# A change to a kernel

A Trainium2 kernel in raw Bass. Each change is traced through the code before it is run; then its result is given, and at the end why.

## The inputs

From the reference program:

~~~python
D_MODEL = 2048
BATCH = 1
SEQ = 256
DEPTH = 1
D_MIX = D_MODEL
D_CONF = D_MIX // 2
D_SC = D_MIX - D_CONF
CONF_KERNEL = 31
SC_KERNEL = 3
D_IN_PROJ = 2 * D_CONF + 3 * D_SC
PEER_HEADS = 8
N_KEYS = 128
N_EXPERTS = N_KEYS * N_KEYS
D_KEY = 256
D_HALF = D_KEY // 2
TOPK_HALF = 16
TOPK = 16
TOKEN_BLOCK = 128
LN_EPS = 1e-5
DEEPNORM_ALPHA = (2.0 * DEPTH) ** 0.25
DEEPNORM_BETA = (8.0 * DEPTH) ** -0.25
kernel_name = 'hybrid_conformer_shortconv_peer_layer'
_drawn_inputs = setup_inputs
def setup_inputs(seed: int = 0) -> dict:
    key = jax.random.key(seed)
    ks = jax.random.split(key, 20)
    f32 = jnp.float32
    L = DEPTH
    def nrm(k, shape, scale):
        return jax.random.normal(k, shape, f32) * scale
    return {
        'x': jax.random.normal(ks[0], (BATCH, SEQ, D_MODEL), f32),
        'w_in': nrm(ks[1], (L, D_MODEL, D_IN_PROJ), D_MODEL ** -0.5),
        'b_in': nrm(ks[2], (L, D_IN_PROJ), 0.02),
        'conf_conv_w': nrm(ks[3], (L, CONF_KERNEL, D_CONF), CONF_KERNEL ** -0.5),
        'conf_conv_b': nrm(ks[4], (L, D_CONF), 0.02),
        'conf_ln_g': 1.0 + nrm(ks[5], (L, D_CONF), 0.02),
        'conf_ln_b': nrm(ks[6], (L, D_CONF), 0.02),
        'sc_conv_w': nrm(ks[7], (L, SC_KERNEL, D_SC), SC_KERNEL ** -0.5),
        'sc_conv_b': nrm(ks[8], (L, D_SC), 0.02),
        'w_out': nrm(ks[9], (L, D_MIX, D_MODEL), D_MIX ** -0.5 * DEEPNORM_BETA),
        'b_out': nrm(ks[10], (L, D_MODEL), 0.02),
        'ln1_g': 1.0 + nrm(ks[11], (L, D_MODEL), 0.02),
        'ln1_b': nrm(ks[12], (L, D_MODEL), 0.02),
        'w_q': nrm(ks[13], (L, D_MODEL, PEER_HEADS * D_KEY), D_MODEL ** -0.5),
        'sub_keys': nrm(ks[14], (L, PEER_HEADS, 2, N_KEYS, D_HALF), D_HALF ** -0.5),
        'peer_u': nrm(ks[15], (L, N_EXPERTS, D_MODEL), D_MODEL ** -0.5),
        'peer_v': nrm(ks[16], (L, N_EXPERTS, D_MODEL), DEEPNORM_BETA),
        'ln2_g': 1.0 + nrm(ks[17], (L, D_MODEL), 0.02),
        'ln2_b': nrm(ks[18], (L, D_MODEL), 0.02),
    }
def setup_inputs(seed=0):
    import zlib
    import numpy as np
    out = dict(_drawn_inputs(seed))
    spreads = {}
    factors = {'conf_ln_g': 2.901, 'conf_ln_b': 3.508, 'sc_conv_b': 2.734, 'ln2_g': 2.826, 'ln2_b': 2.842}
    for name, (base, spread) in spreads.items():
        noise = np.random.default_rng([zlib.crc32(name.encode()), seed]).standard_normal(out[name].shape)
        drawn = base * np.exp(spread * noise) if base else spread * noise
        out[name] = __import__('jax').numpy.asarray(drawn.astype(out[name].dtype))
    for name, factor in factors.items():
        out[name] = (out[name] * factor).astype(out[name].dtype)
    return out
~~~

## The kernel

This version passes the check below. Parts that the changes do not touch are left out, as marked.

~~~python
import concourse.bass as bass
from concourse import mybir
from contextlib import ExitStack
P = 128
T = 256
TB = T // P
D = 2048
KT = D // P
HALF = KT // 2
CONF_TILES = 8
SC_TILES = 8
TAPS = 31
SC_TAPS = 3
HEADS = 8
TOPK = 16
N_KEYS = 128
DCH = 512
NCH = D // DCH
GROUP = 4
GROUPS = N_KEYS // GROUP
QUARTER = 32
GROUPS_Q = QUARTER // GROUP
BATCH = 8
PARTS = 3
ALPHA = 2.0 ** 0.25
EPS = 1e-5
RAW = 4
SPLIT = 4
LEAD = 3
HLEAD = LEAD + 1
AHEAD = 6
UP_FIRST = 12
UP_LOOPS = 6
UP_BATCHES = 3
U_CONF = 0
U_SC = U_CONF + 2 * 2 * CONF_TILES
U_OUT = U_SC + 3 * 2 * SC_TILES
U_Q = U_OUT + NCH * HALF
U_PRE = U_Q + 2 * 2 * HEADS
U_MAIN = U_PRE + AHEAD * GROUP * 2
STEP = 4
GSTEP = GROUP * STEP
U_TAIL = U_MAIN + (GROUPS - AHEAD) * GSTEP
U_END = U_TAIL + AHEAD * 2 * GROUP
PC_B = 0
PC_CW = PC_B + 2 * CONF_TILES + 3 * SC_TILES
PC_CB = PC_CW + CONF_TILES * TAPS
PC_LG = PC_CB + CONF_TILES
PC_LB = PC_LG + CONF_TILES
PC_SW = PC_LB + CONF_TILES
PC_SB = PC_SW + SC_TILES * SC_TAPS
PC_END = PC_SB + SC_TILES
def build(nc, x_t, x_nat, w_in, w_out, w_q, u_w, v_w, params, sub_keys, b_out, ln1_g, ln1_b, ln2_g, ln2_b, out):
# ... lines 54 to 57 left out
    ALU = mybir.AluOpType
    ACT = mybir.ActivationFunctionType
    AX = mybir.AxisListType
    ds = bass.ds
    ctx = ExitStack()
    with ctx:
        def sb(name, shape, dt, where=ctx):
            return where.enter_context(nc.sbuf_tensor(name, shape, dt))
        def sem(name):
            return ctx.enter_context(nc.semaphore(name))
# ... lines 68 to 73 left out
        iota = sb("iota", [P, P], f32)
# ... lines 75 to 108 left out
        route = ExitStack()
# ... lines 110 to 114 left out
        hidx = [sb(f"hidx{i}", [P, TB, TOPK], u32, route) for i in range(2)]
        cv = sb("cv", [P, TB, TOPK], f32, route)
        cidx = sb("cidx", [P, TB, TOPK], u32, route)
        hidx_f = sb("hidx_f", [P, TB, 2 * HEADS, TOPK], f32, route)
        tv = sb("tv", [P, TB, HEADS, TOPK], f32, route)
        tci = sb("tci", [P, TB, HEADS, TOPK], u32, route)
        tab_u = sb("tab_u", [P, 2, TB, HEADS, TOPK], u32, route)
        tab_f = sb("tab_f", [P, 2, TB, HEADS, TOPK], f32, route)
        eq = [sb(f"eq{i}", [P, HEADS, TOPK, TOPK], f32, route) for i in range(2)]
        sel = sb("sel", [P, 3, TB, HEADS, TOPK], f32, route)
        ssum = sb("ssum", [P, TB, HEADS], f32, route)
        route.close()
# ... lines 127 to 129 left out
        bank = [ctx.enter_context(nc.psum_tensor(f"bank{i}", [P, DCH], f32)) for i in range(8)]
# ... lines 131 to 144 left out
        iota_done = sem("iota_done")
# ... lines 146 to 171 left out
        x1lo_done = sem("x1lo_done")
# ... lines 173 to 175 left out
        rt = sem("rt")
# ... lines 177 to 195 left out
        out_done = sem("out_done")
        block = ctx.enter_context(nc.Block())
        PER_HEAD = 2 * 11 + 2 + 12
        def place(m):
            q = m // (T // BATCH) if isinstance(m, int) else 0
            return QUARTER * q, BATCH * m - T * q
        def wait_lo(engine, u, slot_u):
            engine.wait_ge(lo_odd if slot_u % 2 else lo_even, u + (1 if slot_u % 2 else 2))
        @block.sync
        def _(sp):
            def load(slot, src, u=None):
                if u is not None:
                    wait_lo(sp, u - RAW, slot)
                sp.dma_start(raw[:, slot, :], src).then_inc(raw_in[slot], 16)
            def load_x(c):
                sp.dma_start(xt_raw[:, 4 * c:4 * c + 4, :], x_t[:, 4 * c:4 * c + 4, :]).then_inc(xt_in[c], 16)
# ... lines 212 to 219 left out
            def stream(src, base, first, end):
                with sp.Fori(first // RAW, end // RAW) as i:
                    for s in range(RAW):
                        load(s, src[RAW * i + s], base + RAW * i + s)
            stream(w_in, 0, RAW, 4 * RAW)
            sp.dma_start(acc[:, :, :], x_nat.rearrange("(b p) d -> p b d", p=P)).then_inc(xn_in, 16)
            stream(w_in, 0, 4 * RAW, 7 * RAW)
            sp.dma_start(bo[:, :], b_out.to_broadcast([P, D])).then_inc(bo_in, 16)
            stream(w_in, 0, 7 * RAW, 10 * RAW)
            sp.dma_start(keys[:, :], sub_keys).then_inc(keys_in, 16)
            stream(w_in, 0, 10 * RAW, U_OUT)
            stream(w_out, U_OUT, 0, U_Q - U_OUT)
            for dst, src in ((ln_g, ln1_g), (ln_b, ln1_b)):
                sp.dma_start(dst, src.to_broadcast([P, D])).then_inc(ln1_in, 16)
            stream(w_q, U_Q, 0, U_PRE - U_Q)
            stream(u_w, U_PRE, 0, U_MAIN - U_PRE)
# ... lines 236 to 243 left out
            for dst, src in ((ln2g, ln2_g), (ln2b, ln2_b)):
                sp.dma_start(dst, src.to_broadcast([P, D])).then_inc(ln2_in, 16)
            for d in range(NCH):
                for b in range(TB):
# ... lines 248 to 252 left out
        def _(pool):
            nc.gpsimd.iota(iota[:, :], [[1, P]], base=0, channel_multiplier=0,
                           allow_small_or_imprecise_dtypes=True).then_inc(iota_done, 1)
            pool.wait_ge(iota_done, 1)
            nc.gpsimd.tensor_copy(iota_t[:, :, :], iota[:, :].unsqueeze(2).to_broadcast([P, P, BATCH]))\
                .then_inc(iota_done, 1)
            nc.gpsimd.memset(ident[:, :], 0.0).then_inc(pool_done, 1)
            nc.gpsimd.memset(ones[:, :], 1.0 / (CONF_TILES * P)).then_inc(pool_done, 1)
# ... lines 261 to 271 left out
        def _(act):
            act.dma_start(prm[:, :], params).then_inc(prm_in, 16)
            def hi(u, slot_u):
                act.wait_ge(raw_in[slot_u % RAW], 16 // RAW * (u - slot_u % RAW) + 16)
                if not isinstance(u, int) or u >= SPLIT:
                    act.wait_ge(used, USED0 + u - (SPLIT - 1))
                nc.scalar.activation(w_hi[slot_u % SPLIT][:, :], raw[:, slot_u % RAW, :], ACT.Copy).then_inc(hi_done, 1)
            def x_hi(c):
                act.wait_ge(xt_in[c], 16)
                nc.scalar.activation(xt_hi[:, 4 * c:4 * c + 4, :], xt_raw[:, 4 * c:4 * c + 4, :],
                                     ACT.Copy).then_inc(xhi_done, 1)
# ... lines 283 to 319 left out
            def stream_hi(first, n):
                for u in range(first, first + n):
                    hi(u, u)
# ... lines 323 to 347 left out
            with act.Fori(0, HEADS // 2) as i:
                for b in range(4):
# ... lines 350 to 355 left out
                    hi(u + HLEAD + 1, U_Q + 2 * b + HLEAD + 1)
            def gelu(c, bank_no, u_next, again=True):
                act.wait_ge(used, USED0 + u_next)
                if again:
                    act.wait_ge(clo_done, c - AHEAD * GROUP + 1)
                nc.scalar.activation(stash[:, ds(c % (AHEAD * GROUP), 1), :].rearrange("p a t -> p (a t)"),
                                     bank[bank_no][:, 0:T], ACT.Gelu).then_inc(gelu_done, 1)
            def gates_out(m, slot, t0, b):
                act.wait_ge(g_done, m + 1)
                nc.scalar.activation(gates[:, ds(slot, QUARTER), ds(t0, BATCH)].rearrange("p e t -> p t e"),
                                     bank[2 + b][:, :].rearrange("p (t w e) -> p t w e", w=2, e=QUARTER)[:, :, 0, :],
                                     ACT.Copy).then_inc(gates_up, 1)
            def coef_hi(c, r, j):
                act.wait_ge(cf_done, c + 1)
                nc.scalar.activation(c_hi[r][:, j, :],
                                     stash[:, ds(c % (AHEAD * GROUP), 1), :].rearrange("p a t -> p (a t)"),
                                     ACT.Copy).then_inc(chi_done, 1)
            for c in range(UP_FIRST):
                stream_hi(U_PRE + 2 * c + HLEAD, 2)
                if c == 3:
                    act.wait_ge(rt_exp_in, 1)
                    nc.scalar.activation(sel[:, 2], sel[:, 2], ACT.Exp).then_inc(rt_exp, 1)
                gelu(c, c % 2, U_PRE + 2 * c + 2, False)
            act.wait_ge(sel_tr, 1)
            nc.scalar.activation(gate_t[:, 0, :], bank[5][:, 0:T], ACT.Copy).then_inc(tabs_copied, 1)
            def up_pair(i):
                u = U_PRE + 2 * UP_FIRST + 4 * i
                ur = U_PRE + 2 * UP_FIRST
                for b in range(2):
                    m = 2 * UP_BATCHES * i + UP_BATCHES * b
                    for s in range(2):
                        hi(u + 2 * b + HLEAD + s, ur + 2 * b + HLEAD + s)
                    for r in range(UP_BATCHES):
                        gates_out(m + r, *place(m + r), (b * UP_BATCHES + r) % 2)
                    gelu(UP_FIRST + 2 * i + b, b, u + 2 * b + 2, False)
            with act.Fori(0, UP_LOOPS - 1) as i:
                up_pair(i)
            up_pair(UP_LOOPS - 1)
            for c in range(GROUP):
                coef_hi(c, 0, c)
            def group(g, par, ups, builds):
                for j in range(GROUP):
                    if ups:
                        u, ur = U_MAIN + GSTEP * g + STEP * j, U_MAIN + STEP * j
                    else:
                        u, ur = U_TAIL + 2 * GROUP * (g - GROUPS + AHEAD) + 2 * j, U_TAIL + 2 * j
                    if not (isinstance(g, int) and g == GROUPS - 1):
                        coef_hi(GROUP * (g + 1) + j, (par + 1) % 2, j)
                    n = STEP if ups else 2
                    for s in range(n):
                        if s == n - 1 and builds:
                            m = GROUP * (g + 1) + j + T // BATCH
                            gates_out(m, QUARTER * (((g + 1) // GROUPS_Q + 1) % 2),
                                      BATCH * (GROUP * ((g + 1) % GROUPS_Q) + j), j % 2)
                        if not (isinstance(u, int) and u + HLEAD + s >= U_END):
                            hi(u + HLEAD + s, ur + HLEAD + s)
                    if ups:
                        gelu(GROUP * (g + AHEAD) + j, j % 2, u + STEP)
# ... lines 414 to 428 left out
        def _(dve):
            tt = nc.vector.tensor_tensor
            ts = nc.vector.tensor_scalar
            stt = nc.vector.scalar_tensor_tensor
            def lo(u, slot_u):
                if slot_u % 2 == 0:
                    dve.wait_ge(hi_done, u + 1)
                    tt(w_lo[slot_u % SPLIT][:, :], raw[:, slot_u % RAW, :], w_hi[slot_u % SPLIT][:, :].bitcast(f32),
                       ALU.subtract).then_inc(lo_even, 2)
            def stream_lo(first, n):
                for u in range(first, first + n):
                    lo(u, u)
# ... lines 441 to 443 left out
            def x_lo(c):
                dve.wait_ge(xhi_done, c + 1)
                tt(xt_lo[:, 4 * c:4 * c + 4, :], xt_raw[:, 4 * c:4 * c + 4, :],
                   xt_hi[:, 4 * c:4 * c + 4, :].bitcast(f32), ALU.subtract).then_inc(xlo_done, 1)
# ... lines 448 to 453 left out
            def tap(t, k, first_wait):
                a = apad[:, ds(t, 1), k:k + T]
                w = prm[:, ds(PC_CW + TAPS * t + k, 1)]
                s = cacc[:, k % 2, ds(t, 1), :]
                dve.wait_ge(taps_done, TAPS0 + first_wait)
                if k == 0:
                    i = ts(s, a, w, prm[:, ds(PC_CB + t, 1)], ALU.mult, ALU.add)
                elif k == 1:
                    i = ts(s, a, w, None, ALU.mult)
                else:
                    i = stt(s, a, w, s, ALU.mult, ALU.add)
                i.then_inc(taps_done, 1)
            def layer_norm(count, g, b_, done):
                n = [count]
                def link(ins):
                    n[0] += 1
                    ins.then_inc(ln_chain, 1)
# ... lines 471 to 478 left out
                def centre(d, b):
                    sl = slice(d * DCH, (d + 1) * DCH)
                    link(stt(acc[:, b, sl], acc[:, b, sl], mv[:, b, 0:1], g[:, sl], ALU.subtract, ALU.mult))
                    return n[0]
# ... lines 483 to 487 left out
                for k, (d, b) in enumerate(chunks):
# ... lines 489 to 491 left out
                    dve.wait_ge(ln_chain, max(ready[k], r))
                    stt(acc[:, b, sl], acc[:, b, sl], rstd[:, b, :], b_[:, sl], ALU.mult, ALU.add).then_inc(done, 1)
                    if done is x1_done and k >= 2:
                        x1_lo(k - 2)
# ... lines 496 to 498 left out
            def x1_lo(n):
                k4, b = 4 * (n // TB), n % TB
                dve.wait_ge(x1hi_done, n + 1)
                tt(xt_lo[:, k4:k4 + 4, b * P:(b + 1) * P], bank[n][:, :].rearrange("p (k t) -> p k t", t=P),
                   xt_hi[:, k4:k4 + 4, b * P:(b + 1) * P].bitcast(f32), ALU.subtract).then_inc(x1lo_done, 1)
            H1 = 14
            stream_lo(U_CONF + LEAD, 4)
            with dve.Fori(0, CONF_TILES // 2) as i:
                for b in range(2):
# ... lines 508 to 510 left out
                    stt(apad[:, ds(t, 1), TAPS - 1:TAPS - 1 + T].rearrange("p a t -> p (a t)"), bank[b][:, 0:T],
                        prm[:, ds(PC_B + 2 * t, 1)], sig[:, b, :], ALU.add, ALU.mult).then_inc(glu_done, 1)
                    dve.wait_ge(glu_done, GLU0 + t + 1)
                    for s in range(4):
# ... lines 515 to 519 left out
            for b in range(TB):
                stt(acc[:, b, :], acc[:, b, :], ALPHA, bo[:, :], ALU.mult, ALU.add).then_inc(xres_done, 1)
                stream_lo(U_SC + LEAD + 4 + b, 1)
            T1 = H1 * CONF_TILES
            H2 = TAPS - H1
            LO_AT = (1, 4, 7, 10, 13, H2 - 1)
            MIX_AT = 9
# ... lines 527 to 559 left out
            dve.wait_ge(taps_done, TAPS0 + T1 + H2 * CONF_TILES)
            tt(cacc[:, 0, :, :], cacc[:, 0, :, :], cacc[:, 1, :, :], ALU.add).then_inc(cconv_done, 1)
            stream_lo(o + 6, 3)
            dve.wait_ge(mean_done, 1)
# ... lines 564 to 572 left out
            tt(cacc[:, 0, :, :], cacc[:, 0, :, :], lnt[:, 0, :].unsqueeze(1).to_broadcast([P, CONF_TILES, T]),
               ALU.mult).then_inc(cnorm_done, 1)
            stream_lo(o + 13, 1)
            for h in range(2):
# ... lines 577 to 581 left out
            for d in range(NCH):
# ... lines 583 to 586 left out
                for b in range(TB):
                    sl = acc[:, b, d * DCH:(d + 1) * DCH]
                    tt(sl, y_banks[d][b][:, :], sl, ALU.add).then_inc(ln_chain, 1)
                for b in range(TB):
                    dve.wait_ge(ln_chain, 2 * TB * d + b + 1)
# ... lines 592 to 596 left out
            NEG = -3.0e38
            def top16(src, rest, v, idx, first):
                steps = [
                    lambda b: nc.vector.max(v(b, 0), src(b)),
                    lambda b: nc.vector.max_index(idx(b, 0), v(b, 0), src(b)),
                    lambda b: nc.vector.match_replace(rest(b), v(b, 0), src(b), NEG),
                    lambda b: nc.vector.max(v(b, 1), rest(b)),
                    lambda b: nc.vector.max_index(idx(b, 1), v(b, 1), rest(b)),
                ]
                needs = [None, 0, 0, 2, 3]
                for n, step in enumerate(steps):
                    for b in range(TB):
                        if needs[n] is not None:
                            dve.wait_ge(rt, first + 2 * needs[n] + b + 1)
                            dve.nop(nofuse=True)
                        step(b).then_inc(rt, 1)
            dve.wait_ge(iota_done, 2)
            dve.wait_ge(x1lo_done, 8)
            nc.vector.memset(ssum[:, :, :], 0.0).then_inc(rt, PER_HEAD)
            with dve.Fori(0, HEADS // 2) as i:
                for b4 in range(4):
                    u = U_Q + 8 * i + 2 * b4 + LEAD
                    t = 4 * i + b4
                    h = 2 * i + b4 // 2
                    r0 = PER_HEAD * (h + 1) + 11 * (b4 % 2)
                    for s in range(2):
                        lo(u + s, U_Q + 2 * b4 + LEAD + s)
                    dve.wait_ge(s_ready, SC0 + t + 1)
                    dve.nop(nofuse=True)
                    top16(lambda b: bank[2 + b4 % 2][:, b * P:(b + 1) * P],
                          lambda b: srest[:, b, :],
                          lambda b, e: hv[b4 % 2][:, b, 8 * e:8 * e + 8],
                          lambda b, e: hidx[b4 % 2][:, b, 8 * e:8 * e + 8], r0)
                    dve.wait_ge(rt, r0 + 10)
                    nc.vector.tensor_copy(hidx_f[:, :, ds(t, 1), :].rearrange("p b a k -> p b (a k)"),
                                          hidx[b4 % 2][:, :, :]).then_inc(rt, 1)
                    if b4 % 2:
                        r1 = PER_HEAD * (h + 1) + 22
                        dve.wait_ge(rt, r1)
                        for b in range(TB):
                            tt(cand[:, b, :, :],
                               hv[0][:, b, :].unsqueeze(2).to_broadcast([P, TOPK, TOPK]),
                               hv[1][:, b, :].unsqueeze(1).to_broadcast([P, TOPK, TOPK]), ALU.add).then_inc(rt, 1)
                        dve.wait_ge(rt, r1 + 2)
                        dve.nop(nofuse=True)
                        top16(lambda b: cand[:, b, :, :].rearrange("p a k -> p (a k)"),
                              lambda b: crest[:, b, :],
                              lambda b, e: cv[:, b, 8 * e:8 * e + 8],
                              lambda b, e: cidx[:, b, 8 * e:8 * e + 8], r1 + 2)
                        dve.wait_ge(rt, r1 + 12)
                        nc.vector.tensor_copy(tv[:, :, ds(h, 1), :].rearrange("p b a k -> p b (a k)"),
                                              cv[:, :, :]).then_inc(rt, 1)
                        nc.vector.tensor_copy(tci[:, :, ds(h, 1), :].rearrange("p b a k -> p b (a k)"),
                                              cidx[:, :, :]).then_inc(rt, 1)
            R = [PER_HEAD * (HEADS + 1)]
            def link(ins):
                R[0] += 1
                ins.then_inc(rt, 1)
            stream_lo(U_PRE + LEAD, 1)
            dve.wait_ge(rt, R[0])
            tt(sel[:, 2], tv[:, :, :, :], tv[:, :, :, 0:1].to_broadcast([P, TB, HEADS, TOPK]),
               ALU.subtract).then_inc(rt_exp_in, 1)
            link(nc.vector.tensor_single_scalar(tab_u[:, 0], tci[:, :, :, :], 4, ALU.logical_shift_right))
            link(nc.vector.tensor_single_scalar(tab_u[:, 1], tci[:, :, :, :], 15, ALU.bitwise_and))
            dve.wait_ge(rt, R[0])
            link(nc.vector.tensor_copy(tab_f[:, :, :, :, :], tab_u[:, :, :, :, :]))
            stream_lo(U_PRE + LEAD + 1, 1)
            dve.wait_ge(rt, R[0])
            n_eq = 0
            lo_next = U_PRE + LEAD + 2
            for half in range(2):
                for b in range(TB):
                    e = eq[n_eq % 2]
                    n_eq += 1
                    mine = hidx_f[:, b, :, :].rearrange("p (h two) k -> p h two k", two=2)[:, :, half, :]
                    link(tt(e[:, :, :, :], tab_f[:, half, b].unsqueeze(3).to_broadcast([P, HEADS, TOPK, TOPK]),
                            iota[:, 0:TOPK].unsqueeze(1).unsqueeze(1).to_broadcast([P, HEADS, TOPK, TOPK]),
                            ALU.is_equal))
                    stream_lo(lo_next, 1)
                    dve.wait_ge(rt, R[0])
                    link(tt(e[:, :, :, :], e[:, :, :, :], mine.unsqueeze(2).to_broadcast([P, HEADS, TOPK, TOPK]),
                            ALU.mult))
                    stream_lo(lo_next + 1, 1)
                    dve.wait_ge(rt, R[0])
                    link(nc.vector.tensor_reduce(sel[:, half, b], e[:, :, :, :], AX.X, ALU.add))
                    lo_next += 2
            dve.wait_ge(rt_exp, 1)
            link(nc.vector.tensor_reduce(ssum[:, :, :], sel[:, 2], AX.X, ALU.add))
            stream_lo(lo_next, 1)
            dve.wait_ge(rt, R[0])
            link(nc.vector.reciprocal(ssum[:, :, :], ssum[:, :, :]))
            stream_lo(lo_next + 1, 1)
            dve.wait_ge(rt, R[0])
            tt(sel[:, 2], sel[:, 2], ssum[:, :, :].unsqueeze(3).to_broadcast([P, TB, HEADS, TOPK]),
               ALU.mult).then_inc(sel_done, 1)
            lo_next += 2
            stream_lo(lo_next, U_PRE + 2 * UP_FIRST + LEAD - lo_next)
            dve.wait_ge(sel_tr, 1)
            nc.vector.tensor_copy(tab1[:, :], bank[4][:, 0:T]).then_inc(tabs_done, 1)
            nc.vector.tensor_copy(tab2[:, :], bank[4][:, T:2 * T]).then_inc(tabs_done, 1)
            dve.wait_ge(tabs_copied, 1)
            tt(gate_r[:, :], bank[5][:, 0:T], gate_t[:, 0, :], ALU.subtract).then_inc(tabs_done, 1)
            dve.wait_ge(tabs_done, 3)
            nc.vector.tensor_copy(gate_t[:, 1, :], gate_r[:, :]).then_inc(tabs_done, 1)
            dve.wait_ge(tabs_done, 4)
            tt(gate_t[:, 2, :], gate_r[:, :], gate_t[:, 1, :], ALU.subtract).then_inc(tabs_done, 1)
            dve.wait_ge(tabs_done, 5)
            def onehot2(m, key0, t0):
                if not (isinstance(m, int) and m == 0):
                    dve.wait_ge(oh_chain, m)
                tt(oh2[:, :, :], iota_t[:, ds(key0, QUARTER), :],
                   tab2[:, ds(t0, BATCH)].unsqueeze(1).to_broadcast([P, QUARTER, BATCH]), ALU.is_equal)\
                    .then_inc(oh_first, 1)
            def onehot1(m, t0, b):
                if not (isinstance(m, int) and m < 2):
                    dve.wait_ge(g_done, m - 1)
                tt(oh1[b][:, :, :], iota_t[:, :, :],
                   tab1[:, ds(t0, BATCH)].unsqueeze(1).to_broadcast([P, P, BATCH]), ALU.is_equal).then_inc(oh_done, 1)
            def gated(m, t0, b):
                dve.wait_ge(oh_first, m + 1)
                tt(oh2g[b][:, :, :, :], oh2[:, :, :].unsqueeze(1).to_broadcast([P, PARTS, QUARTER, BATCH]),
                   gate_t[:, :, ds(t0, BATCH)].unsqueeze(2).to_broadcast([P, PARTS, QUARTER, BATCH]),
                   ALU.mult).then_inc(oh_chain, 1)
            def build(m, key0, t0, b):
                onehot2(m, key0, t0)
                onehot1(m, t0, b)
                gated(m, t0, b)
            def gates_add(m, slot, t0, b):
                dve.wait_ge(gates_up, m + 1)
                sl = gates[:, ds(slot, QUARTER), ds(t0, BATCH)].rearrange("p e t -> p t e")
                tt(sl, bank[2 + b][:, :].rearrange("p (t w e) -> p t w e", w=2, e=QUARTER)[:, :, 1, :], sl,
                   ALU.add).then_inc(gates_done, 1)
            build(0, 0, 0, 0)
            build(1, 0, BATCH, 1)
            last = (GROUPS_Q + 1) * GROUP
            def up_pair(i):
                u = U_PRE + 2 * UP_FIRST + 4 * i + LEAD
                ur = U_PRE + 2 * UP_FIRST + LEAD
                for r in range(2 * UP_BATCHES):
                    m = 2 * UP_BATCHES * i + r
                    if r % UP_BATCHES < 2:
                        s = 2 * (r // UP_BATCHES) + r % UP_BATCHES
                        lo(u + s, ur + s)
                    gates_add(m, *place(m), r % 2)
                    if not isinstance(m, int) or m + 2 < last:
                        slot, t0 = place(m + 2)
                        build(m + 2, slot, t0, r % 2)
            with dve.Fori(0, UP_LOOPS - 1) as i:
                up_pair(i)
            up_pair(UP_LOOPS - 1)
            def stashed(c):
                return stash[:, ds(c % (AHEAD * GROUP), 1), :].rearrange("p a t -> p (a t)")
            def coef(c, slot, gates_needed):
                dve.wait_ge(gelu_done, c + 1)
                dve.wait_ge(gates_done, GATES0 + gates_needed)
                tt(stashed(c), stashed(c), gates[:, ds(slot, 1), :].rearrange("p a t -> p (a t)"),
                   ALU.mult).then_inc(cf_done, 1)
            def coef_lo(c, r, j):
                dve.wait_ge(chi_done, c + 1)
                tt(c_lo[r][:, j, :], stashed(c), c_hi[r][:, j, :].bitcast(f32), ALU.subtract).then_inc(clo_done, 1)
            dve.wait_ge(xres_done, 3)
            for c in range(GROUP):
                coef(c, c, T // BATCH)
            for c in range(GROUP):
                coef_lo(c, 0, c)
            def add_v(u_next, c, b2):
                dve.wait_ge(used, USED0 + u_next)
                for b in range(TB):
                    sl = acc[:, b, c * DCH:(c + 1) * DCH]
                    i = tt(sl, bank[4 + 2 * (b2 % 2) + b][:, :], sl, ALU.add)
                i.then_inc(acc_done, 1)
            def group(g, par, ups, builds):
                more = not (isinstance(g, int) and g == GROUPS - 1)
                for j in range(GROUP):
                    if ups:
                        u, ur = U_MAIN + GSTEP * g + STEP * j, U_MAIN + STEP * j
                    else:
                        u, ur = U_TAIL + 2 * GROUP * (g - GROUPS + AHEAD) + 2 * j, U_TAIL + 2 * j
                    m = GROUP * (g + 1) + j + T // BATCH
                    t0 = BATCH * (GROUP * ((g + 1) % GROUPS_Q) + j)
                    slot = QUARTER * (((g + 1) // GROUPS_Q + 1) % 2)
                    c = GROUP * (g + 1) + j
                    def split(s):
                        if not (isinstance(u, int) and u + LEAD + s >= U_END):
                            lo(u + LEAD + s, ur + LEAD + s)
                    if more:
                        coef(c, GROUP * ((g + 1) % (2 * GROUPS_Q)) + j, (T // BATCH) * ((g + 1) // GROUPS_Q + 1))
                    if builds:
                        onehot2(m, QUARTER * ((g + 1) // GROUPS_Q + 1), t0)
                    split(0)
                    if more:
                        coef_lo(c, (par + 1) % 2, j)
                    if builds:
                        onehot1(m, t0, j % 2)
                    split(1)
                    if builds:
                        gated(m, t0, j % 2)
                    if ups:
                        split(2)
                    add_v(u + 2, j, j)
                    if ups:
                        split(3)
                    if builds:
                        gates_add(m, slot, t0, j % 2)
# ... lines 801 to 818 left out
        def _(pe):
            mm = nc.tensor.matmul
            def stationary_unit(u, slot_u, half, dst):
                wait_lo(pe, u, slot_u)
                hi_w, lo_w = w_hi[slot_u % SPLIT], w_lo[slot_u % SPLIT]
                for k in range(HALF):
                    kk = HALF * half + k
                    sl = slice(k * P, (k + 1) * P)
                    st, en = half == 0 and k == 0, half == 1 and k == HALF - 1
                    mm(dst, hi_w[:, sl], xt_hi[:, kk, :], start=st, stop=False)
                    mm(dst, hi_w[:, sl], xt_lo[:, kk, :], start=False, stop=False)
                    i = mm(dst, lo_w[:, sl], xt_hi[:, kk, :], start=False, stop=en)
                i.then_inc(used, 1)
# ... lines 832 to 840 left out
            with pe.Fori(0, SC_TILES // 4) as i:
                for b in range(4):
# ... lines 843 to 846 left out
                    for w in range(3):
                        for h in range(2):
                            n = 6 * b + 2 * w + h
                            stationary_unit(U_SC + 24 * i + n, U_SC + n, h, bank[2 * w + b % 2][:, 0:T])
            def out_units(u0, k0, d, first, last):
                for n in range(4):
                    wait_lo(pe, u0 + n, u0 + n)
# ... lines 854 to 891 left out
            pe.wait_ge(keys_in, 16)
            def scores(t, b4, h_pair):
                pe.wait_ge(qt_done, t + 1)
                pe.wait_ge(rt, PER_HEAD * (2 * h_pair + b4 // 2) + 11 * (b4 % 2) + 6)
                for b in range(TB):
                    i = mm(bank[2 + b4 % 2][:, b * P:(b + 1) * P], q_t[b4 % 2][:, b * P:(b + 1) * P],
                           keys[:, ds(N_KEYS * t, N_KEYS)], start=True, stop=True)
                i.then_inc(s_ready, 1)
            with pe.Fori(0, HEADS // 2) as i:
                for b4 in range(4):
                    t = 4 * i + b4
                    n = 2 * b4
                    if b4 == 0:
                        pe.wait_ge(x1lo_done, 4)
                    stationary_unit(U_Q + 8 * i + n, U_Q + n, 0, bank[b4 % 2][:, 0:T])
                    if b4 == 0:
                        pe.wait_ge(x1lo_done, 8)
                    if b4:
                        scores(t - 1, b4 - 1, i)
                    stationary_unit(U_Q + 8 * i + n + 1, U_Q + n + 1, 1, bank[b4 % 2][:, 0:T])
                scores(4 * i + 3, 3, i)
            def up(c, c_ring, u, ur, between=None):
                if not (isinstance(c, int) and c < 2):
                    pe.wait_ge(gelu_done, c - 1)
                for h in range(2):
                    stationary_unit(u + h, ur + h, h, bank[c_ring % 2][:, 0:T])
                    if h == 0 and between:
                        between()
# ... lines 920 to 927 left out
            i.then_inc(sel_tr, 1)
            def gate_batch(m, b):
                pe.wait_ge(oh_done, m + 1)
                pe.wait_ge(oh_chain, m + 1)
                if not (isinstance(m, int) and m < 2):
                    pe.wait_ge(gates_done, GATES0 + m - 1)
                for t in range(BATCH):
                    mm(bank[2 + b][:, 2 * t * QUARTER:2 * (t + 1) * QUARTER], oh1[b][:, :, t],
                       oh2g[b][:, 0:2, :, t].rearrange("p w e -> p (w e)"), start=True, stop=False)
                    i = mm(bank[2 + b][:, 2 * t * QUARTER:(2 * t + 1) * QUARTER], oh1[b][:, :, t],
                           oh2g[b][:, 2, :, t], start=False, stop=True)
                i.then_inc(g_done, 1)
            def up_pair(i):
                for b in range(2):
                    m = 2 * UP_BATCHES * i + UP_BATCHES * b
                    up(UP_FIRST + 2 * i + b, b, U_PRE + 2 * UP_FIRST + 4 * i + 2 * b, U_PRE + 2 * UP_FIRST + 2 * b,
                       lambda: gate_batch(m, b * UP_BATCHES % 2))
                    for r in range(1, UP_BATCHES):
                        gate_batch(m + r, (b * UP_BATCHES + r) % 2)
            with pe.Fori(0, UP_LOOPS - 1) as i:
                up_pair(i)
            up_pair(UP_LOOPS - 1)
            def down(n, par, j, u, ur, free):
                if free:
                    pe.wait_ge(acc_done, n - 1)
                for h in range(2):
                    wait_lo(pe, u + h, ur + h)
                    hi_w, lo_w = w_hi[(ur + h) % SPLIT], w_lo[(ur + h) % SPLIT]
                    for e in range(2):
                        w1, w2 = hi_w[:, e * DCH:(e + 1) * DCH], lo_w[:, e * DCH:(e + 1) * DCH]
                        for b in range(TB):
                            dst = bank[4 + 2 * (j % 2) + b][:, :]
                            a1 = c_hi[par][:, 2 * h + e, b * P:(b + 1) * P]
                            a2 = c_lo[par][:, 2 * h + e, b * P:(b + 1) * P]
                            mm(dst, a1, w1, start=h == 0 and e == 0, stop=False)
                            mm(dst, a1, w2, start=False, stop=False)
                            i = mm(dst, a2, w1, start=False, stop=h == 1 and e == 1)
                    i.then_inc(used, 1)
            def group(g, par, ups, builds):
                first = isinstance(g, int) and g == 0
                for j in range(GROUP):
                    if ups:
                        u, ur = U_MAIN + GSTEP * g + STEP * j, U_MAIN + STEP * j
                    else:
                        u, ur = U_TAIL + 2 * GROUP * (g - GROUPS + AHEAD) + 2 * j, U_TAIL + 2 * j
                    if j == 0:
                        pe.wait_ge(clo_done, GROUP * (g + 1))
                    down(GROUP * g + j, par % 2, j, u, ur, not (first and j < 2))
                    if ups:
                        up(GROUP * (g + AHEAD) + j, j, u + 2, ur + 2,
                           (lambda: gate_batch(GROUP * (g + 1) + j + T // BATCH, j % 2)) if builds else None)
            group(0, 0, True, True)
            with pe.Fori(0, 11) as p:
                for b in range(2):
# ... lines 982 to 989 left out
_OUT_SHAPE = (1, T, D)
def kernel(**inputs):
# ... lines 992 to 998 left out
    def stationary_units(w):
        n = w.shape[1] // P
        return w.reshape(2, HALF, P, n, P).transpose(3, 0, 2, 1, 4)
# ... lines 1002 to 1027 left out
    for name, value in laid.items():
        value = _np.ascontiguousarray(value)
        arrays[f"in_{name}_dram"] = value
        args.append(nc.dram_tensor(f"in_{name}_dram", value.shape, _mybir.dt.from_np(value.dtype),
                                   kind="ExternalInput").ap())
    args.append(nc.dram_tensor("out_dram", _OUT_SHAPE[1:], _mybir.dt.float32, kind="ExternalOutput").ap())
# ... lines 1034 to 1037 left out
~~~

## The check

Each version is built for the chip and then run in the instruction-level simulator with its race detector on. The run must end, and the outputs must be finite and agree with the reference within bounds. A version can fail by a data race, a semaphore race, a deadlock, NaN or inf, wrong values, a read of memory that it has not written, or a refusal by the build. The simulator fills memory that was never written with NaN and refuses most reads of bytes that still belong to an earlier tile.

## Change 1, to the kernel above

~~~diff
--- before.py
+++ after.py
@@ -29,9 +29,8 @@
 LEAD = 3
 HLEAD = LEAD + 1
 AHEAD = 6
-UP_FIRST = 12
-UP_LOOPS = 6
-UP_BATCHES = 3
+UP_FIRST = 8
+UP_LOOPS = 8
 U_CONF = 0
 U_SC = U_CONF + 2 * 2 * CONF_TILES
 U_OUT = U_SC + 3 * 2 * SC_TILES
@@ -115,12 +114,13 @@
         hidx = [sb(f"hidx{i}", [P, TB, TOPK], u32, route) for i in range(2)]
         cv = sb("cv", [P, TB, TOPK], f32, route)
         cidx = sb("cidx", [P, TB, TOPK], u32, route)
-        hidx_f = sb("hidx_f", [P, TB, 2 * HEADS, TOPK], f32, route)
+        hidx_f = sb("hidx_f", [P, TB, 2 * HEADS, TOPK], bf16, route)
         tv = sb("tv", [P, TB, HEADS, TOPK], f32, route)
         tci = sb("tci", [P, TB, HEADS, TOPK], u32, route)
         tab_u = sb("tab_u", [P, 2, TB, HEADS, TOPK], u32, route)
-        tab_f = sb("tab_f", [P, 2, TB, HEADS, TOPK], f32, route)
-        eq = [sb(f"eq{i}", [P, HEADS, TOPK, TOPK], f32, route) for i in range(2)]
+        tab_f = sb("tab_f", [P, 2, TB, HEADS, TOPK], bf16, route)
+        iota16 = sb("iota16", [P, TOPK, TOPK], bf16, route)
+        eq = [sb(f"eq{i}", [P, HEADS, TOPK, TOPK], bf16, route) for i in range(2)]
         sel = sb("sel", [P, 3, TB, HEADS, TOPK], f32, route)
         ssum = sb("ssum", [P, TB, HEADS], f32, route)
         route.close()
@@ -196,9 +196,15 @@
         out_done = sem("out_done")
         block = ctx.enter_context(nc.Block())
         PER_HEAD = 2 * 11 + 2 + 12
-        def place(m):
-            q = m // (T // BATCH) if isinstance(m, int) else 0
-            return QUARTER * q, BATCH * m - T * q
+        def batches(g, j):
+            if isinstance(g, int) and g == 0:
+                for r in range(2):
+                    n = 2 * j + r
+                    yield n + T // BATCH, QUARTER, QUARTER, BATCH * n, n % 2
+            else:
+                q = (g + 1) // GROUPS_Q + 1
+                n = GROUP * ((g + 1) % GROUPS_Q) + j
+                yield GROUP * (g + 1) + j + T // BATCH, QUARTER * q, QUARTER * (q % 2), BATCH * n, j % 2
         def wait_lo(engine, u, slot_u):
             engine.wait_ge(lo_odd if slot_u % 2 else lo_even, u + (1 if slot_u % 2 else 2))
         @block.sync
@@ -378,19 +384,15 @@
                 gelu(c, c % 2, U_PRE + 2 * c + 2, False)
             act.wait_ge(sel_tr, 1)
             nc.scalar.activation(gate_t[:, 0, :], bank[5][:, 0:T], ACT.Copy).then_inc(tabs_copied, 1)
-            def up_pair(i):
-                u = U_PRE + 2 * UP_FIRST + 4 * i
-                ur = U_PRE + 2 * UP_FIRST
-                for b in range(2):
-                    m = 2 * UP_BATCHES * i + UP_BATCHES * b
-                    for s in range(2):
-                        hi(u + 2 * b + HLEAD + s, ur + 2 * b + HLEAD + s)
-                    for r in range(UP_BATCHES):
-                        gates_out(m + r, *place(m + r), (b * UP_BATCHES + r) % 2)
-                    gelu(UP_FIRST + 2 * i + b, b, u + 2 * b + 2, False)
-            with act.Fori(0, UP_LOOPS - 1) as i:
-                up_pair(i)
-            up_pair(UP_LOOPS - 1)
+            with act.Fori(0, UP_LOOPS) as i:
+                u = U_PRE + 2 * UP_FIRST + 4 * i + HLEAD
+                ur = U_PRE + 2 * UP_FIRST + HLEAD
+                for n in range(4):
+                    m = 4 * i + n
+                    hi(u + n, ur + n)
+                    if n % 2:
+                        gelu(UP_FIRST + 2 * i + n // 2, n // 2, u - HLEAD + n + 1, False)
+                    gates_out(m, 0, BATCH * m, n % 2)
             for c in range(GROUP):
                 coef_hi(c, 0, c)
             def group(g, par, ups, builds):
@@ -404,9 +406,8 @@
                     n = STEP if ups else 2
                     for s in range(n):
                         if s == n - 1 and builds:
-                            m = GROUP * (g + 1) + j + T // BATCH
-                            gates_out(m, QUARTER * (((g + 1) // GROUPS_Q + 1) % 2),
-                                      BATCH * (GROUP * ((g + 1) % GROUPS_Q) + j), j % 2)
+                            for m, _, slot, t0, r in batches(g, j):
+                                gates_out(m, slot, t0, r)
                         if not (isinstance(u, int) and u + HLEAD + s >= U_END):
                             hi(u + HLEAD + s, ur + HLEAD + s)
                     if ups:
@@ -612,21 +613,22 @@
                         step(b).then_inc(rt, 1)
             dve.wait_ge(iota_done, 2)
             dve.wait_ge(x1lo_done, 8)
+            stream_lo(U_Q + LEAD, 6 - LEAD)
+            nc.vector.tensor_copy(iota16[:, :, :], iota[:, 0:TOPK].unsqueeze(2).to_broadcast([P, TOPK, TOPK]))\
+                .then_inc(iota_done, 1)
             nc.vector.memset(ssum[:, :, :], 0.0).then_inc(rt, PER_HEAD)
             with dve.Fori(0, HEADS // 2) as i:
                 for b4 in range(4):
-                    u = U_Q + 8 * i + 2 * b4 + LEAD
                     t = 4 * i + b4
                     h = 2 * i + b4 // 2
                     r0 = PER_HEAD * (h + 1) + 11 * (b4 % 2)
-                    for s in range(2):
-                        lo(u + s, U_Q + 2 * b4 + LEAD + s)
                     dve.wait_ge(s_ready, SC0 + t + 1)
                     dve.nop(nofuse=True)
                     top16(lambda b: bank[2 + b4 % 2][:, b * P:(b + 1) * P],
                           lambda b: srest[:, b, :],
                           lambda b, e: hv[b4 % 2][:, b, 8 * e:8 * e + 8],
                           lambda b, e: hidx[b4 % 2][:, b, 8 * e:8 * e + 8], r0)
+                    lo(U_Q + 8 * i + 2 * b4 + 6, U_Q + 2 * b4 + 6)
                     dve.wait_ge(rt, r0 + 10)
                     nc.vector.tensor_copy(hidx_f[:, :, ds(t, 1), :].rearrange("p b a k -> p b (a k)"),
                                           hidx[b4 % 2][:, :, :]).then_inc(rt, 1)
@@ -652,7 +654,10 @@
             def link(ins):
                 R[0] += 1
                 ins.then_inc(rt, 1)
-            stream_lo(U_PRE + LEAD, 1)
+            lo_next = [U_PRE + 6]
+            def lo_even_unit():
+                lo(lo_next[0], lo_next[0])
+                lo_next[0] += 2
             dve.wait_ge(rt, R[0])
             tt(sel[:, 2], tv[:, :, :, :], tv[:, :, :, 0:1].to_broadcast([P, TB, HEADS, TOPK]),
                ALU.subtract).then_inc(rt_exp_in, 1)
@@ -660,37 +665,43 @@
             link(nc.vector.tensor_single_scalar(tab_u[:, 1], tci[:, :, :, :], 15, ALU.bitwise_and))
             dve.wait_ge(rt, R[0])
             link(nc.vector.tensor_copy(tab_f[:, :, :, :, :], tab_u[:, :, :, :, :]))
-            stream_lo(U_PRE + LEAD + 1, 1)
+            lo_even_unit()
             dve.wait_ge(rt, R[0])
-            n_eq = 0
-            lo_next = U_PRE + LEAD + 2
-            for half in range(2):
-                for b in range(TB):
-                    e = eq[n_eq % 2]
-                    n_eq += 1
-                    mine = hidx_f[:, b, :, :].rearrange("p (h two) k -> p h two k", two=2)[:, :, half, :]
-                    link(tt(e[:, :, :, :], tab_f[:, half, b].unsqueeze(3).to_broadcast([P, HEADS, TOPK, TOPK]),
-                            iota[:, 0:TOPK].unsqueeze(1).unsqueeze(1).to_broadcast([P, HEADS, TOPK, TOPK]),
-                            ALU.is_equal))
-                    stream_lo(lo_next, 1)
-                    dve.wait_ge(rt, R[0])
-                    link(tt(e[:, :, :, :], e[:, :, :, :], mine.unsqueeze(2).to_broadcast([P, HEADS, TOPK, TOPK]),
-                            ALU.mult))
-                    stream_lo(lo_next + 1, 1)
-                    dve.wait_ge(rt, R[0])
-                    link(nc.vector.tensor_reduce(sel[:, half, b], e[:, :, :, :], AX.X, ALU.add))
-                    lo_next += 2
+            dve.wait_ge(iota_done, 3)
+            decodes = [(half, b) for half in range(2) for b in range(TB)]
+            def matches(n):
+                half, b = decodes[n]
+                link(tt(eq[n % 2][:, :, :, :], tab_f[:, half, b].unsqueeze(2).to_broadcast([P, HEADS, TOPK, TOPK]),
+                        iota16[:, :, :].unsqueeze(1).to_broadcast([P, HEADS, TOPK, TOPK]), ALU.is_equal))
+            matches(0)
+            for n, (half, b) in enumerate(decodes):
+                e = eq[n % 2]
+                mine = hidx_f[:, b, :, :].rearrange("p (h two) k -> p h two k", two=2)[:, :, half, :]
+                if n % 2:
+                    lo_even_unit()
+                dve.wait_ge(rt, R[0])
+                link(tt(e[:, :, :, :], e[:, :, :, :], mine.unsqueeze(3).to_broadcast([P, HEADS, TOPK, TOPK]),
+                        ALU.mult))
+                if n % 2 == 0:
+                    lo_even_unit()
+                product = R[0]
+                if n + 1 < len(decodes):
+                    matches(n + 1)
+                dve.wait_ge(rt, product)
+                link(nc.vector.tensor_reduce(sel[:, half, b], e[:, :, :, :].rearrange("p h j k -> p h k j"),
+                                             AX.X, ALU.add))
+                if n == 2:
+                    lo_even_unit()
             dve.wait_ge(rt_exp, 1)
             link(nc.vector.tensor_reduce(ssum[:, :, :], sel[:, 2], AX.X, ALU.add))
-            stream_lo(lo_next, 1)
             dve.wait_ge(rt, R[0])
             link(nc.vector.reciprocal(ssum[:, :, :], ssum[:, :, :]))
-            stream_lo(lo_next + 1, 1)
+            lo_even_unit()
             dve.wait_ge(rt, R[0])
             tt(sel[:, 2], sel[:, 2], ssum[:, :, :].unsqueeze(3).to_broadcast([P, TB, HEADS, TOPK]),
                ALU.mult).then_inc(sel_done, 1)
-            lo_next += 2
-            stream_lo(lo_next, U_PRE + 2 * UP_FIRST + LEAD - lo_next)
+            while lo_next[0] < U_PRE + 2 * UP_FIRST + LEAD:
+                lo_even_unit()
             dve.wait_ge(sel_tr, 1)
             nc.vector.tensor_copy(tab1[:, :], bank[4][:, 0:T]).then_inc(tabs_done, 1)
             nc.vector.tensor_copy(tab2[:, :], bank[4][:, T:2 * T]).then_inc(tabs_done, 1)
@@ -728,22 +739,18 @@
                    ALU.add).then_inc(gates_done, 1)
             build(0, 0, 0, 0)
             build(1, 0, BATCH, 1)
-            last = (GROUPS_Q + 1) * GROUP
-            def up_pair(i):
+            with dve.Fori(0, UP_LOOPS) as i:
                 u = U_PRE + 2 * UP_FIRST + 4 * i + LEAD
                 ur = U_PRE + 2 * UP_FIRST + LEAD
-                for r in range(2 * UP_BATCHES):
-                    m = 2 * UP_BATCHES * i + r
-                    if r % UP_BATCHES < 2:
-                        s = 2 * (r // UP_BATCHES) + r % UP_BATCHES
-                        lo(u + s, ur + s)
-                    gates_add(m, *place(m), r % 2)
-                    if not isinstance(m, int) or m + 2 < last:
-                        slot, t0 = place(m + 2)
-                        build(m + 2, slot, t0, r % 2)
-            with dve.Fori(0, UP_LOOPS - 1) as i:
-                up_pair(i)
-            up_pair(UP_LOOPS - 1)
+                for n in range(4):
+                    m = 4 * i + n
+                    lo(u + n, ur + n)
+                    gates_add(m, 0, BATCH * m, n % 2)
+                    if n < 2:
+                        build(m + 2, 0, BATCH * (m + 2), n % 2)
+                    else:
+                        nxt = m + 2
+                        build(nxt, QUARTER * (nxt // (T // BATCH)), BATCH * (nxt % (T // BATCH)), n % 2)
             def stashed(c):
                 return stash[:, ds(c % (AHEAD * GROUP), 1), :].rearrange("p a t -> p (a t)")
             def coef(c, slot, gates_needed):
@@ -772,17 +779,30 @@
                         u, ur = U_MAIN + GSTEP * g + STEP * j, U_MAIN + STEP * j
                     else:
                         u, ur = U_TAIL + 2 * GROUP * (g - GROUPS + AHEAD) + 2 * j, U_TAIL + 2 * j
-                    m = GROUP * (g + 1) + j + T // BATCH
-                    t0 = BATCH * (GROUP * ((g + 1) % GROUPS_Q) + j)
-                    slot = QUARTER * (((g + 1) // GROUPS_Q + 1) % 2)
                     c = GROUP * (g + 1) + j
+                    turn = list(batches(g, j)) if builds else []
+                    if isinstance(g, int) and g == 0:
+                        for m, key0, slot, t0, r in turn:
+                            gates_add(m, slot, t0, r)
+                            if m + 2 < GROUP * 2 + T // BATCH:
+                                build(m + 2, key0, t0 + 2 * BATCH, r)
+                            if r == 0:
+                                lo(u + LEAD, ur + LEAD)
+                                coef(c, GROUP + j, T // BATCH)
+                        for s in range(1, 3):
+                            lo(u + LEAD + s, ur + LEAD + s)
+                        coef_lo(c, 1, j)
+                        add_v(u + 2, j, j)
+                        lo(u + LEAD + 3, ur + LEAD + 3)
+                        continue
+                    m, key0, slot, t0, r = turn[0] if builds else (None,) * 5
                     def split(s):
                         if not (isinstance(u, int) and u + LEAD + s >= U_END):
                             lo(u + LEAD + s, ur + LEAD + s)
                     if more:
                         coef(c, GROUP * ((g + 1) % (2 * GROUPS_Q)) + j, (T // BATCH) * ((g + 1) // GROUPS_Q + 1))
                     if builds:
-                        onehot2(m, QUARTER * ((g + 1) // GROUPS_Q + 1), t0)
+                        onehot2(m, key0, t0)
                     split(0)
                     if more:
                         coef_lo(c, (par + 1) % 2, j)
@@ -897,19 +917,19 @@
                     i = mm(bank[2 + b4 % 2][:, b * P:(b + 1) * P], q_t[b4 % 2][:, b * P:(b + 1) * P],
                            keys[:, ds(N_KEYS * t, N_KEYS)], start=True, stop=True)
                 i.then_inc(s_ready, 1)
-            with pe.Fori(0, HEADS // 2) as i:
+            def q_tiles(i, last):
                 for b4 in range(4):
-                    t = 4 * i + b4
                     n = 2 * b4
-                    if b4 == 0:
-                        pe.wait_ge(x1lo_done, 4)
-                    stationary_unit(U_Q + 8 * i + n, U_Q + n, 0, bank[b4 % 2][:, 0:T])
-                    if b4 == 0:
-                        pe.wait_ge(x1lo_done, 8)
-                    if b4:
-                        scores(t - 1, b4 - 1, i)
                     stationary_unit(U_Q + 8 * i + n + 1, U_Q + n + 1, 1, bank[b4 % 2][:, 0:T])
-                scores(4 * i + 3, 3, i)
+                    if not (last and b4 == 3):
+                        stationary_unit(U_Q + 8 * i + n + 2, U_Q + n + 2, 0, bank[(b4 + 1) % 2][:, 0:T])
+                    scores(4 * i + b4, b4, i)
+            pe.wait_ge(x1lo_done, 4)
+            stationary_unit(U_Q, U_Q, 0, bank[0][:, 0:T])
+            pe.wait_ge(x1lo_done, 8)
+            with pe.Fori(0, HEADS // 2 - 1) as i:
+                q_tiles(i, False)
+            q_tiles(HEADS // 2 - 1, True)
             def up(c, c_ring, u, ur, between=None):
                 if not (isinstance(c, int) and c < 2):
                     pe.wait_ge(gelu_done, c - 1)
@@ -937,16 +957,11 @@
                     i = mm(bank[2 + b][:, 2 * t * QUARTER:(2 * t + 1) * QUARTER], oh1[b][:, :, t],
                            oh2g[b][:, 2, :, t], start=False, stop=True)
                 i.then_inc(g_done, 1)
-            def up_pair(i):
+            with pe.Fori(0, UP_LOOPS) as i:
                 for b in range(2):
-                    m = 2 * UP_BATCHES * i + UP_BATCHES * b
                     up(UP_FIRST + 2 * i + b, b, U_PRE + 2 * UP_FIRST + 4 * i + 2 * b, U_PRE + 2 * UP_FIRST + 2 * b,
-                       lambda: gate_batch(m, b * UP_BATCHES % 2))
-                    for r in range(1, UP_BATCHES):
-                        gate_batch(m + r, (b * UP_BATCHES + r) % 2)
-            with pe.Fori(0, UP_LOOPS - 1) as i:
-                up_pair(i)
-            up_pair(UP_LOOPS - 1)
+                       lambda: gate_batch(4 * i + 2 * b, 0))
+                    gate_batch(4 * i + 2 * b + 1, 1)
             def down(n, par, j, u, ur, free):
                 if free:
                     pe.wait_ge(acc_done, n - 1)
@@ -973,9 +988,12 @@
                     if j == 0:
                         pe.wait_ge(clo_done, GROUP * (g + 1))
                     down(GROUP * g + j, par % 2, j, u, ur, not (first and j < 2))
+                    turn = list(batches(g, j)) if builds else []
+                    if len(turn) == 2:
+                        gate_batch(turn[0][0], turn[0][4])
                     if ups:
                         up(GROUP * (g + AHEAD) + j, j, u + 2, ur + 2,
-                           (lambda: gate_batch(GROUP * (g + 1) + j + T // BATCH, j % 2)) if builds else None)
+                           (lambda: gate_batch(turn[-1][0], turn[-1][4])) if builds else None)
             group(0, 0, True, True)
             with pe.Fori(0, 11) as p:
                 for b in range(2):
~~~

### Trace

1. The diff, in order.
   - Constants: `UP_FIRST` 12→8, `UP_LOOPS` 6→8, `UP_BATCHES` removed.
   - SBUF: `hidx_f`, `tab_f`, `eq` become bf16; `iota16` [P,16,16] bf16 is added to `route`.
   - `place` gives way to `batches(g, j)`: m, key0, slot, t0, parity.
   - ACT: the up loop does four `hi`, two `gelu`, four `gates_out` per trip; in `group`, `gates_out` runs over `batches`.
   - DVE: router loop has one even `lo` per tile, `iota16` copy (iota_done), decode by `matches`, up loop of four batches, a special body for g == 0.
   - PE: `q_tiles` order, up loop, an extra `gate_batch` in `group` (banks 2, 3; g_done).

2. Unit numbers. U_SC=32, U_OUT=80, U_Q=112, U_PRE=144, U_MAIN=192. `lo` works only on even slots. Are all even units covered once? `stream_lo(U_Q + LEAD, 6 - LEAD)` covers 115..117, so 116. The loop `lo(U_Q + 8 * i + 2 * b4 + 6, ...)` gives 118 at t=0, 132 at t=7, 148 at t=15. `lo_next = [U_PRE + 6]` is 150; the calls give 150 (after tab_f), 152 (n=0), 154 (n=1), 156 and 158 (n=2), 160 (n=3), 162. The while limit is 163, so it adds nothing. The up loop starts at 163 and gives 164, 166, up to 194. Group 0 starts at 195 and gives 196, 198. The count of `lo_even` matches `wait_lo`.

3. Space. `hidx_f` and `tab_f` each save 1024 bytes, the two `eq` save 4096 each, `iota16` costs 512. The region shrinks.

4. Decode values. `iota16[p,j,k]` = j. `matches` writes eq[h,j,k] = (tab_f[h,k] == j); the product takes `mine.unsqueeze(3)`, hidx[h,j]; the reduce over "p h k j" gives hidx[h, tab[h,k]]. Indices up to 127 and positions up to 15 are exact in bf16, one term is nonzero, and the output `sel` is f32.

5. Can `matches(n + 1)` overwrite an `eq` still being read? matches(2) writes eq[0], which reduce(0) reads. Before mult(1), `dve.wait_ge(rt, R[0])` includes reduce(0)'s increment. matches(3) is covered the same way by the wait before mult(2). The wait on `product` covers the multiply before its reduce; the Trainium skill says same-engine read-after-write needs such a wait. `iota16` is written after `x1lo_done` 8, and read after `dve.wait_ge(iota_done, 3)`.

6. PE `q_tiles`. New order: 0h0 | 0h1, 1h0, s0 | 1h1, 2h0, s1 | 2h1, 3h0, s2 | 3h1, 4h0, s3. Only s3 moves behind 4h0. 4h0 writes bank 0, last filled by tile 2; s2 has already waited `qt_done` 3, so tile 2 has been copied out. Is unit U_Q+8 ready? Its lo follows top16 of t=1, needing only s1. For s2, `rt` must reach 42, which is the sixth increment of tile 0's top16 over a base of 36. Closed. The last trip omits unit U_Q+32 through `last`.

7. ACT prefix with UP_FIRST=8. The Exp at c==3 waits `rt_exp_in`, signalled before any decode. DVE reaches lo(160) before its `rt_exp` wait, and hi(160) is issued at c=6, after the Exp. PE has lo 150 to 158 for units up to 159. No cycle among the printed lines. The PE transposes are partly left out.

8. Up loop, first trip. PE: unit 160, batch 0, unit 161, batch 1, unit 162, batch 2, unit 163, batch 3. ACT: hi(164) needs unit 160 consumed, gates_out(0) needs g_done 1, hi(165), gelu(8), gates_out(1), hi(166), and so on. DVE: gates_add(0), build(2), lo(164), gates_add(1), build(3). Batch 2 waits oh_done 3 and gates_done GATES0+1, both supplied before. The middle trip i=3 has m=12..15 and t0=96..120, builds up to 17. The last, i=7, has m=28..31; its builds are 30 and 31, then 32 and 33 with key0=32, t0=0 and 8. After it `gates_up` is 32 and `g_done` can be 32.

9. After the up loop, ACT and DVE run four coefficients: `for c in range(GROUP): coef(c, c, T // BATCH)` brings `cf_done` to 4, and coef_hi(0..3) need at most 4. `clo_done` reaches 4. Closed.

10. Group 0, j=0 on PE. `clo_done` 4 is met; down(0) uses units 192, 193; then `gate_batch(32, 0)` waits oh_done 33 and gates_done GATES0+31, met; up(24) uses unit 194, with batch 33 between. PE can supply g_done 33.

11. Group 0, j=0 on DVE. `turn` is [(32, 32, 32, 0, 0), (33, 32, 32, 8, 1)]. The first instruction is `gates_add(m, slot, t0, r)` with m=32, whose first line is `dve.wait_ge(gates_up, m + 1)`: gates_up ≥ 33. Then comes build(34), and only after that `if r == 0:` reaches `coef(c, GROUP + j, T // BATCH)` with c=4, the fifth cf_done increment.

12. Group 0, j=0 on ACT. Does gates_out(32) come before anything that needs coef(4)? The body starts `if not (isinstance(g, int) and g == GROUPS - 1): coef_hi(GROUP * (g + 1) + j, ...)`. That is coef_hi(4), whose line `act.wait_ge(cf_done, c + 1)` needs cf_done ≥ 5. gates_out(32) is reached only at `if s == n - 1 and builds`, s=3, after coef_hi(4) and three `hi`. ACT's stream is in program order, so gates_out(32) cannot pass that wait.

13. The cycle: DVE waits gates_up 33, which only gates_out(32) gives; ACT waits cf_done 5, which only coef(4), later on DVE, gives. Is there another source? gates_up is incremented in `gates_out`, once per batch, 32 times in the up loop. cf_done is incremented only in `coef`, four times earlier. The ACT call of group 0 is in lines left out, but the printed body puts coef_hi first for any g below 31. In the passing version DVE did `coef` first in the group and gates_add last, and four extra batches had been taken earlier, so the two waits never faced each other.

14. Remaining places. build(34..39) alternates oh buffers, with onehot1 waiting g_done m-1, so buffer reuse is guarded. g=1 gives m=40+j, t0=64+8j, slot 32, continuing from 39. The lambda over `turn` runs within the same j. No ordering fault appears there.

15. Weighing. No build refusal and no earlier race shows in the traced lines; the decode, the q order and the up loop close. The crossed waits at the start of group 0 occur on every schedule, ahead of any output. The forecast is a hang with DVE on gates_up 33 and ACT on cf_done 5.

Verdict before the run: it deadlocks (chance of passing: 4 in 100).

### Result

The version deadlocked.

~~~text
DeadlockException: Deadlock detected!
simulate(): machine quiescent with 45 timeline(s) still parked — deadlock:
  core 0 I-11706: parked on SemWait { wait: SyncWait { sync_type: semaphore, id: 105, ant_name: Some("lo_even"), wait_mode: sem_ge_reg, wait_value: None, wait_reg: Some("SP_tmp_365") }, receive_overhead_ns: 0 }
  core 0 I-1256: parked on SemWait { wait: SyncWait { sync_type: semaphore, id: 163, ant_name: Some("cf_done"), wait_mode: sem_ge_imm, wait_value: Some(5), wait_reg: None }, receive_overhead_ns: 8 }
  core 0 I-490: parked on SemWait { wait: SyncWait { sync_type: semaphore, id: 104, ant_name: Some("hi_done"), wait_mode: sem_ge_reg, wait_value: None, wait_reg: Some("Pool_tmp_488") }, receive_overhead_ns: 8 }
  core 0 I-5192: parked on SemWait { wait: SyncWait { sync_type: semaphore, id: 161, ant_name: Some("gates_up"), wait_mode: sem_ge_imm, wait_value: Some(33), wait_reg: None }, receive_overhead_ns: 7 }
  core 0 I-8995: parked on SemWait { wait: SyncWait { sync_type: semaphore, id: 105, ant_name: Some("lo_even"), wait_mode: sem_ge_imm, wait_value: Some(198), wait_reg: None }, receive_overhead_ns: 29 }
[cut]
~~~

## Trying a fix

Step 13 found it: `gates_up` parked at 33 is `gates_add` of batch 32, and `cf_done` parked at 5 is `coef_hi(4)`. `lo_even` 198 is the matrix engine at unit 196, downstream. Calling `coef` before the batches supplies `cf_done` and keeps the doubled batches.

~~~diff
--- before.py
+++ after.py
@@ -783,4 +783,5 @@
                     turn = list(batches(g, j)) if builds else []
                     if isinstance(g, int) and g == 0:
+                        coef(c, GROUP + j, T // BATCH)
                         for m, key0, slot, t0, r in turn:
                             gates_add(m, slot, t0, r)
@@ -789,5 +790,4 @@
                             if r == 0:
                                 lo(u + LEAD, ur + LEAD)
-                                coef(c, GROUP + j, T // BATCH)
                         for s in range(1, 3):
                             lo(u + LEAD + s, ur + LEAD + s)
~~~

`coef(4)` needs `gelu_done` 5 and `gates_done` GATES0+32, both already due. ACT then takes `coef_hi(4)`, `hi(196)` to `hi(198)` and both `gates_out` calls; those need units 192 to 194 and batches 32 and 33, which PE supplies without unit 196. Later turns repeat this, and `gates_done` reaches GATES0+40 before group 1. The coefficients read gate rows 4 to 7, disjoint from rows 32 upward. The risk is a fault in left-out lines or wrong values that the hang hid. Chance of passing: 88 in 100.

The patched version passed the check.

The pass confirms that with `coef` ahead of the batches the run ends with accepted values; the patched version was not run on a chip. The patch cures the cycle. It gives up only having `gates_add` and `build` of each first batch issued ahead of `coef`; the doubled batches stay. The code shows another place, not tried: ACT's group 0 could issue its `gates_out` calls before `coef_hi`.

## Why change 1 failed

The rule is that an engine's stream does not pass its own unmet wait, so two engines must not each stand at a wait that only an increment behind the other's wait can meet. The code's counts and the message show it. Before the change, `coef` opened each turn of a DVE group, ahead of that turn's gate batch. The Trainium skill's page on debugging hangs lists unsatisfiable semaphore waits as a cause of hangs, so a chip would hang too; not run.

The trace in hindsight. The forecast was right, and steps 11 to 13 decided it. Step 13 rested partly on ACT's group call, which is left out; the `cf_done` park is what that printed body predicts for g=0. The pass of the patched version supports steps 2 to 10 in the simulator: the unit count, the bf16 decode, the `eq` reuse, the `q_tiles` order, the up loop and PE's part of group 0 are unchanged there. It also supports step 14's buffer guards, since the `build` calls up to 39 remain. The trace named no second fault, and the run showed none.

To carry over. When work is moved within an engine's stream, for example from a prologue into a peeled group, write both engines' waits and increments in program order. For each wait, check that the increment which meets it does not stand behind a wait that only a later instruction of the waiting engine can meet.
